# A change to a kernel

A Trainium2 kernel in Tile. Each change is traced through the code before it is run; then its result is given, and at the end why.

## The reference

~~~python
import jax, jax.numpy as jnp
from jax import lax
import numpy as np
D_MODEL = 1024
BATCH = 1
SEQ = 1024
DEPTH = 1
N_HEADS = 8
HEAD_DIM = 64
ATTN_WIDTH = N_HEADS * HEAD_DIM
IDX_HEADS = 8
IDX_DIM = 64
TOPK_MAX = 256
Q_BLOCK = 128
CONV_CH = 512
CONV_WIDTH = 31
D_FF = -(-8 * D_MODEL // (3 * 256)) * 256
N_MOD = 6
EPS = 1e-6
kernel_name = "hybrid_dsa_conformer_gated_block"
def _in_split_sizes():
    return [ATTN_WIDTH, ATTN_WIDTH, ATTN_WIDTH,
            IDX_HEADS * IDX_DIM, IDX_DIM, IDX_HEADS,
            2 * CONV_CH, D_MODEL, D_MODEL]
def rmsnorm(x, g):
    xf = x.astype(jnp.float32)
    y = xf * lax.rsqrt(jnp.mean(xf * xf, axis=-1, keepdims=True) + EPS) * g.astype(jnp.float32)
    return y.astype(x.dtype)
def layernorm(x, g, b):
    xf = x.astype(jnp.float32)
    mu = jnp.mean(xf, axis=-1, keepdims=True)
    var = jnp.mean(jnp.square(xf - mu), axis=-1, keepdims=True)
    y = (xf - mu) * lax.rsqrt(var + EPS) * g.astype(jnp.float32) + b.astype(jnp.float32)
    return y.astype(x.dtype)
def modulate(h, shift, scale):
    return h * (1.0 + scale[:, None, :]) + shift[:, None, :]
def dsa_attention(q, k, v, q_idx, k_idx, w_idx):
    B, S = q.shape[0], q.shape[1]
    topk = min(TOPK_MAX, S // 4)
    n_blocks = S // Q_BLOCK
    f32 = jnp.float32
    slopes = jnp.exp2(-8.0 * jnp.arange(1, N_HEADS + 1, dtype=f32) / N_HEADS)
    key_pos = jnp.arange(S)
    k_idx32 = k_idx.astype(f32)
    gather = jax.vmap(lambda arr, ix: arr[ix])
    def one_block(i):
        start = i * Q_BLOCK
        qb = lax.dynamic_slice_in_dim(q, start, Q_BLOCK, axis=1).astype(f32)
        qib = lax.dynamic_slice_in_dim(q_idx, start, Q_BLOCK, axis=1).astype(f32)
        wb = lax.dynamic_slice_in_dim(w_idx, start, Q_BLOCK, axis=1).astype(f32)
        q_pos = start + jnp.arange(Q_BLOCK)
        idx_logits = jnp.einsum('btjd,bsd->btjs', qib, k_idx32) * (IDX_DIM ** -0.5)
        score = jnp.einsum('btj,btjs->bts', wb, jax.nn.relu(idx_logits))
        causal = key_pos[None, :] <= q_pos[:, None]
        score = jnp.where(causal[None], score, -jnp.inf)
        _, sel = lax.top_k(score, topk)
        k_sel = gather(k, sel).astype(f32)
        v_sel = gather(v, sel).astype(f32)
        s = jnp.einsum('bthd,btkhd->bhtk', qb, k_sel) * (HEAD_DIM ** -0.5)
        dist = (q_pos[None, :, None] - sel).astype(f32)
        s = s - slopes[None, :, None, None] * dist[:, None]
        valid = sel <= q_pos[None, :, None]
        s = jnp.where(valid[:, None], s, -jnp.inf)
        p = jax.nn.softmax(s, axis=-1)
        out = jnp.einsum('bhtk,btkhd->bthd', p, v_sel)
        return out.astype(q.dtype)
    outs = lax.map(one_block, jnp.arange(n_blocks))
    return jnp.transpose(outs, (1, 0, 2, 3, 4)).reshape(B, S, N_HEADS * HEAD_DIM)
def conformer_conv(u, w_dw, b_dw, ln_g, ln_b):
    a, g = jnp.split(u, 2, axis=-1)
    z = a * jax.nn.sigmoid(g)
    z = lax.conv_general_dilated(z, w_dw, window_strides=(1,), padding=[(CONV_WIDTH - 1, 0)],
                                 dimension_numbers=('NWC', 'WIO', 'NWC'),
                                 feature_group_count=CONV_CH) + b_dw
    z = layernorm(z, ln_g, ln_b)
    return jax.nn.silu(z)
def setup_inputs(seed: int = 0) -> dict:
    key = jax.random.key(seed)
    ks = jax.random.split(key, 20)
    n_in = sum(_in_split_sizes())
    def nrm(k, shape, fan_in, gain=1.0):
        return jax.random.normal(k, shape, jnp.float32) * (gain * fan_in ** -0.5)
    def gain_vec(k, shape):
        return 1.0 + 0.02 * jax.random.normal(k, shape, jnp.float32)
    def small(k, shape):
        return 0.02 * jax.random.normal(k, shape, jnp.float32)
    return {
        "x": jax.random.normal(ks[0], (BATCH, SEQ, D_MODEL), jnp.float32),
        "c": jax.random.normal(ks[1], (BATCH, D_MODEL), jnp.float32),
        "norm_mix_g": gain_vec(ks[2], (DEPTH, D_MODEL)),
        "w_in": nrm(ks[3], (DEPTH, D_MODEL, n_in), D_MODEL),
        "w_dw": nrm(ks[4], (DEPTH, CONV_WIDTH, 1, CONV_CH), CONV_WIDTH),
        "b_dw": small(ks[5], (DEPTH, CONV_CH)),
        "conv_ln_g": gain_vec(ks[6], (DEPTH, CONV_CH)),
        "conv_ln_b": small(ks[7], (DEPTH, CONV_CH)),
        "w_attn_proj": nrm(ks[8], (DEPTH, ATTN_WIDTH, D_MODEL), ATTN_WIDTH),
        "w_conv_proj": nrm(ks[9], (DEPTH, CONV_CH, D_MODEL), CONV_CH),
        "w_out": nrm(ks[10], (DEPTH, D_MODEL, D_MODEL), D_MODEL),
        "norm_ffn_g": gain_vec(ks[11], (DEPTH, D_MODEL)),
        "w_ffn_in": nrm(ks[12], (DEPTH, D_MODEL, 2 * D_FF), D_MODEL),
        "w_ffn_out": nrm(ks[13], (DEPTH, D_FF, D_MODEL), D_FF),
        "w_ada": nrm(ks[14], (DEPTH, D_MODEL, N_MOD * D_MODEL), D_MODEL, 0.5),
        "b_ada": small(ks[15], (DEPTH, N_MOD * D_MODEL)),
        "norm_final_g": gain_vec(ks[16], (D_MODEL,)),
    }
def reference(x, c, norm_mix_g, w_in, w_dw, b_dw, conv_ln_g, conv_ln_b, w_attn_proj,
              w_conv_proj, w_out, norm_ffn_g, w_ffn_in, w_ffn_out, w_ada, b_ada, norm_final_g):
    B, S, _ = x.shape
    split_at = list(np.cumsum(_in_split_sizes())[:-1])
    c_act = jax.nn.silu(c)
    for l in range(DEPTH):
        mod = c_act @ w_ada[l] + b_ada[l]
        sh_m, sc_m, g_m, sh_f, sc_f, g_f = jnp.split(mod, N_MOD, axis=-1)
        h = modulate(rmsnorm(x, norm_mix_g[l]), sh_m, sc_m)
        proj = h @ w_in[l]
        q, k, v, qi, ki, wi, u, ga, gb = jnp.split(proj, split_at, axis=-1)
        q = q.reshape(B, S, N_HEADS, HEAD_DIM)
        k = k.reshape(B, S, N_HEADS, HEAD_DIM)
        v = v.reshape(B, S, N_HEADS, HEAD_DIM)
        qi = qi.reshape(B, S, IDX_HEADS, IDX_DIM)
        wi = wi * (IDX_HEADS ** -0.5)
        y_attn = dsa_attention(q, k, v, qi, ki, wi) @ w_attn_proj[l]
        y_conv = conformer_conv(u, w_dw[l], b_dw[l], conv_ln_g[l], conv_ln_b[l]) @ w_conv_proj[l]
        merged = jax.nn.sigmoid(ga) * y_attn + jax.nn.sigmoid(gb) * y_conv
        x = x + g_m[:, None, :] * (merged @ w_out[l])
        h = modulate(rmsnorm(x, norm_ffn_g[l]), sh_f, sc_f)
        a, b = jnp.split(h @ w_ffn_in[l], 2, axis=-1)
        x = x + g_f[:, None, :] * ((jax.nn.silu(a) * b) @ w_ffn_out[l])
    return rmsnorm(x, norm_final_g)
_drawn_inputs = setup_inputs
def setup_inputs(seed=0):
    import zlib
    import numpy as np
    out = dict(_drawn_inputs(seed))
    spreads = {}
    factors = {'norm_mix_g': 5.052,
     'b_dw': 8.0,
     'conv_ln_g': 24.801,
     'conv_ln_b': 25.67,
     'norm_ffn_g': 8.0,
     'norm_final_g': 8.029}
    for name, (base, spread) in spreads.items():
        noise = np.random.default_rng([zlib.crc32(name.encode()), seed]).standard_normal(out[name].shape)
        drawn = base * np.exp(spread * noise) if base else spread * noise
        out[name] = __import__('jax').numpy.asarray(drawn.astype(out[name].dtype))
    for name, factor in factors.items():
        out[name] = (out[name] * factor).astype(out[name].dtype)
    return out
~~~

## The kernel

This version passes the check below. Parts that the changes do not touch are left out, as marked.

~~~python
import itertools
import numpy as np
from collections import deque
from contextlib import ExitStack
import concourse.bass as bass
import concourse.tile as tile
from concourse import mybir
from concourse.masks import make_identity
from concourse._compat import with_exitstack
# ... lines 10 to 15 stand in the diff
DRAM = bass.MemoryType.DRAM
P = 128
S = 1024
D = 1024
KC = 8
NH = 8
TB = 8
DFF = 2816
NF = DFF // P
CW = 31
EPS = 1e-6
BIG = 1.0e30
TOPK = 256
RSQRT_MAGIC = float(0x5F3759DF)
C_Q, C_K, C_V, C_QI, C_KI = 0, 512, 1024, 1536, 2048
C_UA, C_UG, C_GA, C_GB = 2120, 2632, 3144, 4168
@with_exitstack
def block_kernel(ctx, tc, x, c, norm_mix_g, w_in, w_dw, b_dw, conv_ln_g, conv_ln_b, w_attn_proj,
                 w_conv_proj, w_out, norm_ffn_g, w_ffn_in, w_ffn_out, w_ada, b_ada, norm_final_g, out):
    nc = tc.nc
    v_ = nc.vector
    s_ = nc.scalar
    g_ = nc.gpsimd
    x = x[0]
    out = out[0]
    w_in = w_in[0]
    w_ffn_in = w_ffn_in[0]
    w_ffn_out = w_ffn_out[0]
    w_ada = w_ada[0]
    w_ap = w_attn_proj[0]
    w_cp = w_conv_proj[0]
    w_o = w_out[0]
    uid = [0]
    def nm(base):
        uid[0] += 1
        return f"{base}_{uid[0]}"
    cpool = ctx.enter_context(tc.tile_pool(name="cpool", bufs=1))
    wpool = ctx.enter_context(tc.tile_pool(name="wpool", bufs=2))
    hpool = ctx.enter_context(tc.tile_pool(name="hpool", bufs=2))
    ps1 = ctx.enter_context(tc.tile_pool(name="ps1", bufs=2, space=PSUM))
    dpool = ctx.enter_context(tc.tile_pool(name="dpool", bufs=1, space=DRAM))
    def pool(stack, name, side="left"):
        return stack.enter_context(tc.tile_pool(name=name, bufs=1, side=side, reuse_waits="tile"))
    def cst(shape, name, dt=F32):
        return cpool.tile(shape, dt, name=name, tag=name)
    def H(name):
        return hpool.tile([P, KC, 2, 512], F32R, name=nm(name), tag="H")
    def pj():
        return ps1.tile([P, 512], F32, name=nm("pj"), tag="pj", bufs=2)
    def pt():
        return ps1.tile([P, 512], F32, name=nm("pt"), tag="pt", bufs=2)
    def pv():
        return ps1.tile([P, 512], F32, name=nm("pv"), tag="pv", bufs=1)
    def qk():
        return ps1.tile([P, 512], F32, name=nm("qk"), tag="qk", bufs=3)
    def dram(name, shape):
        return dpool.tile(list(shape), F32, name=name, tag=name)
    ident = cst([P, P], "ident")
    make_identity(nc, ident)
    ones = cst([P, 1], "ones")
    g_.memset(ones, 1.0)
    def rsqrt(dst, src, n, scale):
        v = cpool.tile([P, n], F32, name=nm("rv"), tag=f"rv{n}", bufs=2)
        hv = cpool.tile([P, n], F32, name=nm("rh"), tag=f"rh{n}", bufs=2)
        tmp = cpool.tile([P, n], F32, name=nm("rs"), tag=f"rs{n}", bufs=2)
        v_.tensor_scalar(v, src, scale, EPS, op0=ALU.mult, op1=ALU.add)
        v_.tensor_scalar(dst.bitcast(I32), v.bitcast(I32), 1, None, op0=ALU.logical_shift_right)
        v_.tensor_scalar(hv, src, -0.5 * scale, -0.5 * EPS, op0=ALU.mult, op1=ALU.add)
        v_.tensor_scalar(dst.bitcast(I32), dst.bitcast(I32), -1.0, RSQRT_MAGIC, op0=ALU.mult, op1=ALU.add)
        for _ in range(3):
            if n == 1:
                v_.scalar_tensor_tensor(tmp, dst, hv, dst, op0=ALU.mult, op1=ALU.mult)
            else:
                v_.tensor_tensor(tmp, hv, dst, op=ALU.mult)
                v_.tensor_tensor(tmp, tmp, dst, op=ALU.mult)
            v_.scalar_tensor_tensor(dst, tmp, 1.5, dst, op0=ALU.add, op1=ALU.mult)
    def after(ins, prev):
        tc.add_manual_dep(ins.ins, prev.ins.name,
                          mybir.DependencyInfo(mybir.DependencyClass.NoSync, mybir.DependencyReason.DATA),
                          reason="order")
    lo_eng = [g_]
    def split_w(st, view, places=None, eng=None):
        hi, lo = places or [wpool.tile([P, 1024], F32R, name=nm(t), tag=t, bufs=2) for t in ("wh", "wl")]
# ... lines 99 to 101 left out
    def load_wcols(w, n0, m=P, nk=KC, places=None, st=None, eng=None):
        if st is None:
            st = wpool.tile([P, 1024], F32, name=nm("ws"), tag="ws", bufs=2)
# ... lines 105 to 124 left out
    cols = cst([P, nrow], "cols")
    dwc = cst([P, CW * 4], "dwc")
# ... lines 127 to 133 left out
    v_.tensor_scalar(ln_half, ln_half, 0.5, None, op0=ALU.mult)
# ... lines 135 to 137 left out
    cact = cst([P, KC], "cact")
    c_col = cols[:, off["c"] : off["c"] + KC]
    s_.activation(cact, c_col, AF.Tanh, scale=0.5)
    v_.scalar_tensor_tensor(cact, cact, 1.0, c_col, op0=ALU.add, op1=ALU.mult)
    v_.tensor_scalar(cact, cact, 0.5, None, op0=ALU.mult)
    mods = cst([P, 48], "mods")
    def norm_tiles(xt, junk):
        n = len(xt)
        ss = cpool.tile([P, n], F32, name=nm("ss"), tag=f"ss{n}", bufs=2)
        rst = cpool.tile([P, n], F32, name=nm("rst"), tag=f"rst{n}", bufs=2)
        for i, t in enumerate(xt):
            s_.activation(junk(i), t, AF.Square, accum_out=ss[:, i : i + 1])
        rsqrt(rst, ss, n, 1.0 / D)
        return rst
    def c_wide(pl):
        t = pl.tile([P, KC, 32], F32, name=nm("c32"), tag="c32", bufs=1)
        g_.memset(t, 0.0)
# ... lines 155 to 158 left out
    sG = cst([P, KC], "sG")
    first_w = []
    with tc.tile_pool(name="start", bufs=1) as st_pool:
        xs, pieces = [], []
        def T(name, tag, bufs, shape=(P, 1024)):
            return st_pool.tile(list(shape), F32, name=nm(name), tag=tag, bufs=bufs)
# ... lines 165 to 200 left out
        def prep_mod(q4):
# ... lines 202 to 215 left out
            ks = slice(2 * q4, 2 * q4 + 2)
# ... lines 217 to 238 left out
            prep_mod(q4)
            prep_h(q4, 0)
            prep_h(q4, 1)
            if q4:
                mm_first(2 * q4 - 2)
                mm_first(2 * q4 - 1)
        mm_first(6)
        mm_first(7)
    def hview(tiles, half, k):
        d = tiles[half][:, k] if not isinstance(tiles[half], list) else tiles[half][k]
        if isinstance(d, tuple):
            return d
        return d[:, 0, :], d[:, 1, :]
    def mm_block(w, rhs, evac, m=P, nk=KC, halves=(0, 1), bank=pj):
        wh, wl = w
        for half in halves:
            p_ = bank()
            for k in range(nk):
                hh, hl = hview(rhs, half, k)
                nc.tensor.matmul(p_[:m], wh[:, k, :], hh, start=(k == 0), stop=False)
                nc.tensor.matmul(p_[:m], wh[:, k, :], hl, start=False, stop=False)
                nc.tensor.matmul(p_[:m], wl[:, k, :], hh, start=False, stop=(k == nk - 1))
            evac(half, p_)
    def mm_steps(load, rhs, evac, m=P, nk=KC, side=0):
        wh, wl = load()
        for half in range(2):
            p_ = pj()
            for k in range(nk):
                hh, hl = hview(rhs, half, k)
                nc.tensor.matmul(p_[:m], wh[:, k, :], hh, start=(k == 0), stop=False)
                nc.tensor.matmul(p_[:m], wh[:, k, :], hl, start=False, stop=False)
                nc.tensor.matmul(p_[:m], wl[:, k, :], hh, start=False, stop=(k == nk - 1))
                if k == nk - 1:
                    evac(half, p_)
                yield
        run_side(side)
    def proj(n0, evac, m=P, side=0, places=None):
        return mm_steps(lambda: load_wcols(w_in, n0, m, places=places), h0, evac, m, side=side)
    fillq = deque()
    owed = [0.0]
    soon = []
    def step():
        if next(fillq[0], fillq) is fillq:
            fillq.popleft()
            return False
        for e in list(soon):
            e[0] -= 1
            if e[0] == 0:
                soon.remove(e)
                e[1]()
        return True
    def fill(n):
        owed[0] += n
        while owed[0] >= 1.0 and fillq:
            if step():
                owed[0] -= 1.0
        if not fillq:
            owed[0] = 0.0
    def drain(gen=None):
        while fillq and (gen is None or gen in fillq):
            step()
        while soon:
            soon.pop(0)[1]()
    def cyc(fs):
        i = 0
        while True:
            yield fs[i % len(fs)]()
            i += 1
    def hs(half):
        return slice(half * 512, half * 512 + 512)
    tstack, astack = ExitStack(), ExitStack()
    tpool = pool(tstack, "tpool")
    c32 = c_wide(tpool)
    apool = pool(astack, "apool", "right")
    def QT(name, shape=(P, 1024), dt=F32R):
        return tpool.tile(list(shape), dt, name=nm(name), tag="qt", bufs=12)
    def HT(name, tag, bufs):
        return tpool.tile([P, 512], F32, name=nm(name), tag=tag, bufs=bufs)
    PCOLS = {2: 768, 3: 512, 4: 640, 5: 768, 6: 896, 7: 1024}
    def PB(name, tb):
# ... lines 319 to 325 stand in the diff
        return dwc[:, j * 4 + cc : j * 4 + cc + 1]
    rows_d = {seg: dram(f"modrow{seg}", (KC, P)) for seg in (2, 5)}
    def rest_mod():
        for a in (2, 4):
            pm = pv()
            def load(k):
                ts = [AT("mst", t, (P, 1024), bufs=2 if t == "PT" else 1) for t in (("PT", "o"), ("PT", "cz"))[k % 2]]
                for i, t in enumerate(ts):
                    nc.sync.dma_start(t, w_ada[k * P : (k + 1) * P, (a + i) * D : (a + i + 1) * D])
                return ts
            ahead = [load(0), load(1)]
            yield
            yield
            for k in range(KC):
                ts = ahead.pop(0)
                for j in range(4):
                    nc.tensor.matmul(pm[32 * j : 32 * j + 32, :], c32[:, k, :], ts[j // 2][:, hs(j % 2)],
                                     start=(k == 0), stop=(k == KC - 1))
                if k + 2 < KC:
                    ahead.append(load(k + 2))
                yield
            r_ = HT("mr", "sg", 3)
            s_.activation(r_, pm, AF.Copy)
            yield
            pc = pt()
            for n in range(4):
                nc.tensor.transpose(pc[:, n * P : (n + 1) * P], r_[:, n * P : (n + 1) * P], ident)
            ms = slice(a * 8, a * 8 + 16)
            four = lambda t, o: t[:, o : o + 16].rearrange("p (j n) -> p j n", j=4)
            v_.tensor_tensor(four(mods, a * 8), pc.rearrange("p (n j z) -> p j n z", n=4, j=4)[:, :, :, 0],
                             four(cols, off["b_ada"] + a * 8), op=ALU.add)
            yield
        mrows.extend(rows_d)
    def mod_rows():
        for seg in mrows:
            pm = pt()
            nc.tensor.transpose(pm[:KC, :P], mods[:, seg * 8 : seg * 8 + 8], ident)
            r_ = HT("mrow", "sg", 3)[:KC, :P]
            s_.activation(r_, pm[:KC, :P], AF.Copy, scale=0.5 if seg == 2 else 1.0)
            nc.scalar.dma_start(rows_d[seg], r_)
    mrows = []
    def conv_pool(cc, z, y, lo, hi, prs, prev):
        after(g_.tensor_scalar(y[:, lo:hi], z[:, lo:hi], tap(cc, CW - 1), col("b_dw", cc), op0=ALU.mult, op1=ALU.add),
              prev)
        yield
        for sft in range(1, CW):
            a = max(lo, sft)
            pr = prs(sft)
            g_.tensor_scalar(pr[:, : hi - a], z[:, a - sft : hi - sft], tap(cc, CW - 1 - sft), 0.0,
                             op0=ALU.mult, op1=ALU.add)
            g_.tensor_tensor(y[:, a:hi], y[:, a:hi], pr[:, : hi - a], op=ALU.add)
            yield
        nc.sync.dma_start(y_d[cc][:, lo:hi], y[:, lo:hi])
        yield
    rest = rest_mod()
    def side_work():
        yield from rest
    sides = [side_work()]
    def run_side(n):
        for _ in range(n):
            next(sides[0], None)
    y_d = [dram(f"y{i}", (P, S)) for i in range(4)]
    z_d = [dram(f"z{i}", (P, S)) for i in range(4)]
    zs = []
    for cc in range(4):
        sg = [HT("usig", "sg", 3) for _ in range(2)]
        z = QT("z", dt=F32)
        def evac_g(half, p_):
            s_.activation(sg[half], p_, AF.Tanh, scale=0.5)
        def evac_a(half, p_):
            v_.scalar_tensor_tensor(z[:, hs(half)], sg[half], 1.0, p_, op0=ALU.add, op1=ALU.mult)
        if cc == 0:
            w_next = load_wcols(w_in, C_UG + P, places=[QT("wq") for _ in range(2)])
            for ev, pp in zip((evac_g, evac_a), first_p):
                for half in range(2):
                    ev(half, pp[half])
        else:
            for n0, ev in ((C_UG, evac_g), (C_UA, evac_a)):
                if cc == 1 and n0 == C_UG:
                    fillq.append(mm_steps(lambda: w_next, h0, ev, side=SU))
                else:
                    places = [QT("wq") for _ in range(2)] if cc == 1 else None
# ... lines 408 to 412 left out
    def conv_tiles(cc):
        z, y = AT("cz", "cz", (P, 1024)), AT("cy", "cy", (P, 1024))
        nc.sync.dma_start(z, z_d[cc])
        return z, y
    def dconv(cc, z, y, end=S, prev=None):
        first = v_.tensor_scalar(y[:, :end], z[:, :end], tap(cc, CW - 1), col("b_dw", cc), op0=ALU.mult, op1=ALU.add)
        if prev is not None:
            after(first, prev)
# ... lines 421 to 427 left out
    KHH = QT("KHH")
    KLL = QT("KLL")
    wiT = QT("wiT", (8, 1024), F32)
# ... lines 431 to 439 left out
    wi = cst([P, TB, 8], "wi")
    fillq.append(proj(C_KI, evac_ki, m=72, side=1))
    drain()
    def stack_q(half, p_, r, q, scale):
        sl = hs(half)
        o = 64 - r
        s_.activation(q[r : r + 64, sl], p_[r : r + 64, :], AF.Copy, scale=scale)
        v_.scalar_tensor_tensor(q[o : o + 64, sl], p_[r : r + 64, :], scale, q[r : r + 64, sl].bitcast(F32),
                                op0=ALU.mult, op1=ALU.subtract)
    def parts(L):
        return [(0, L)] if L <= 512 else [(0, L // 2), (L // 2, L)]
# ... lines 451 to 457 left out
    def proj_qi(jb):
        QSI[jb] = qs = [QT("QSI") for _ in range(2)]
# ... lines 460 to 464 left out
    sgb_d = [dram(f"sgb{i}", (P, S)) for i in range(KC)]
    o_d = [dram(f"o{i}", (P, S)) for i in range(4)]
    q_d = [dram(f"q{i}", (P, S)) for i in range(KC)]
    def gate(n0, dst, side=0):
        def evac(half, p_):
            sg = HT("gsig", "sg", 3)
            s_.activation(sg, p_, AF.Tanh, scale=0.5)
            nc.scalar.dma_start(dst[:, hs(half)], sg)
        return proj(n0, evac, side=side)
    QS, KH, KL, VT = {}, {}, {}, {}
    def proj_q(p):
        QS[p] = qs = [QT("QS") for _ in range(2)]
        def evac_q(half, p_):
            for a in range(2):
                stack_q(half, p_, a * 64, qs[a], 2.0 ** (2 * p + a - 2))
        yield from proj(C_Q + p * P, evac_q)
    def proj_k(p):
        KH[p], KL[p] = kh, kl = [[QT(n) for _ in range(2)] for n in ("KH", "KL")]
        def evac_k(half, p_):
            sl = hs(half)
            for a in range(2):
                r = a * 64
                hh, ll = kh[a], kl[a]
                s_.activation(hh[r : r + 64, sl], p_[r : r + 64, :], AF.Copy)
                v_.tensor_tensor(ll[r : r + 64, sl], p_[r : r + 64, :], hh[r : r + 64, sl].bitcast(F32),
                                 op=ALU.subtract)
                for t_ in (hh, ll):
                    nc.sync.dma_start(t_[64 - r : 128 - r, sl].bitcast(F32), t_[r : r + 64, sl].bitcast(F32))
        yield from proj(C_K + p * P, evac_k)
    def proj_v(p):
        VT[p] = vt = [QT("V", (P, 4, 2, 2, 64)) for _ in range(2)]
        v32s = []
        def evac_v(half, p_):
            v32 = HT("v32", "sg", 3)
            s_.activation(v32, p_, AF.Copy)
            v32s.append(v32)
        def turn(half):
            v32 = v32s[half]
            t_ = pt()
            for i in range(4):
                nc.tensor.transpose(t_[:, i * P : (i + 1) * P], v32[:, i * P : (i + 1) * P], ident)
            tv = t_.rearrange("p (c h d) -> p c h d", c=4, h=2)
            s_.activation(vt[half][:, :, :, 0, :], tv, AF.Copy)
            v_.tensor_tensor(vt[half][:, :, :, 1, :], tv, vt[half][:, :, :, 0, :].bitcast(F32), op=ALU.subtract)
        for i, _ in enumerate(proj(C_V + p * P, evac_v)):
            yield
            if i == KC + 3:
                turn(0)
        soon.append([6, lambda: turn(1)])
    def gb(n, side=0):
        return gate(C_GB + n * P, sgb_d[n], side)
    qis = [proj_qi(jb) for jb in range(4)]
    fillq += qis + [proj_q(0), proj_k(0), proj_v(0)]
    fillq += [gate(C_GA + n * P, sga_d[n], SB) for n in range(KC)] + [gb(n, SB) for n in range(4)]
    fill(8)
    p_ = pt()
    for tb in range(TB):
        nc.tensor.transpose(p_[:, tb * 8 : tb * 8 + 8], wiT[0:8, tb * P : (tb + 1) * P], ident[0:8, 0:8])
    v_.tensor_scalar(wi, p_[:, :64].rearrange("p (a b) -> p a b", b=8), 8.0 ** -0.5, None, op0=ALU.mult)
    for jb in range(4):
        drain(qis[jb])
        for tb in range(2, TB):
            L = (tb + 1) * P
            if tb % 2:
                run_side(SI)
            for a in range(2):
                j = jb * 2 + a
                r = PB("relu", tb)
                for t_, c0, c1 in qk_mm(QSI[jb][a], KHH, KLL, tb):
                    s_.activation(r[:, c0:c1], t_[:, : c1 - c0], AF.Relu, scale=64.0 ** -0.5)
                if j == 0:
                    v_.tensor_scalar(M[tb], r[:, :L], wi[:, tb, 0:1], None, op0=ALU.mult)
                else:
                    v_.scalar_tensor_tensor(M[tb], r[:, :L], wi[:, tb, j : j + 1], M[tb], op0=ALU.mult, op1=ALU.add)
                fill(RI)
    for tb in range(2, TB):
        dsl = M[tb][:, tb * P : (tb + 1) * P]
        last_m = g_.affine_select(dsl, dsl, pattern=[[-1, P]], compare_op=ALU.is_ge, fill=-BIG, base=0,
                                  channel_multiplier=1)
    for _ in rest:
# ... lines 545 to 555 stand in the diff
    for _ in sides[0]:
        pass
    mod_rows()
    gz, gy = (AT(t, "PT", (P, 1024), bufs=2) for t in ("gz", "gy"))
    nc.sync.dma_start(gz, z_d[3])
    for lo in (0, 512):
        for _ in conv_pool(3, gz, gy, lo, lo + 512, lambda i: AT("pr", ("osh", "yl")[i % 2], (P, 512)), last_m):
            pass
# ... lines 564 to 594 stand in the diff
        else:
# ... lines 596 to 632 stand in the diff
    def ln_load(half, i):
        yls[half, i] = yl = AT("yl", "yl", (P, 4, P)) if i % 2 else HT("yl", "sg", 3).rearrange("p (a b) -> p a b", a=4)
        tb = half * 4 + i
        for cc in range(4):
            nc.sync.dma_start(yl[:, cc, :], y_d[cc][:, tb * P : (tb + 1) * P])
    def ln_stats(half, i):
        if i == 0:
            zn[half] = [AT("zn", t, (P, 1024)) for t in ("cy", "cz")]
        yl = yls[half, i]
        t_ = pt()
        for cc in range(4):
            nc.tensor.transpose(t_[:, cc * P : (cc + 1) * P], yl[:, cc, :], ident)
        zv = zn[half][i // 2][:, (i % 2) * 512 : (i % 2) * 512 + 512]
        s_.activation(zv, t_, AF.Copy)
        st6 = cpool.tile([P, 6], F32, name=nm("st6"), tag="st6", bufs=2)
        mv = cpool.tile([P, 2], F32, name=nm("mv"), tag="mv", bufs=2)
        rs = cpool.tile([P, 1], F32, name=nm("rsd"), tag="rsd", bufs=2)
        v_.bn_stats(st6, zv)
        v_.bn_aggr(mv, st6)
        rsqrt(rs, mv[:, 1:2], 1, 1.0)
        v_.tensor_scalar(zv, zv, mv[:, 0:1], rs, op0=ALU.subtract, op1=ALU.mult)
    def ln_back(half, cc):
        t_ = pt()
        for i in range(4):
            o0 = (i % 2) * 512 + cc * P
            nc.tensor.transpose(t_[:, i * P : (i + 1) * P], zn[half][i // 2][:, o0 : o0 + P], ident)
        c32, th = HT("c32", "sg", 3), AT("th", "yl", (P, 512))
        s_.activation(c32, t_, AF.Identity, scale=col("ln_g", cc), bias=col("ln_b", cc))
        s_.activation(th, t_, AF.Tanh, scale=col("ln_g", cc), bias=col("ln_b", cc))
        v_.scalar_tensor_tensor(c32, th, 1.0, c32, op0=ALU.add, op1=ALU.mult)
        nc.scalar.dma_start(c_d[cc][:, hs(half)], c32)
    packs = ([[0], [1, 3], [2]], [[0], [1], [2], [3], [4], [5, 7], [6]])
    pairs = [{} for _ in range(4)]
    groups = [dict(p=p, a=a, half=half) for p in range(4) for a in range(2) for half in range(2)]
# ... lines 667 to 672 stand in the diff
            g_.memset(pair["sums"], 0.0)
        if "pr" not in g:
            if g["half"] == 0:
                t0, t1 = PB("P", 2), PB("P", 3)
                g["pr"] = {0: t0[:, 0:128], 1: t0[:, 128:384], 2: t0[:, 384:768], 3: t1}
            else:
                g["pr"] = {t: PB("P", t) for t in range(4, 8)}
        init = 3.0e38
        res = qk_mm(QS[p][a], KH[p][a], KL[p][a], tb)
        for i, (t_, c0, c1) in enumerate(res):
            m = pair["mins"][:, tb, a, i : i + 1]
            ttr = v_.tensor_tensor_reduce(t_[:, : c1 - c0], t_[:, : c1 - c0], M[tb][:, c0:c1],
                                          -(2.0 ** -(2 * p + a + 1)), init, op0=ALU.add, op1=ALU.min, accum_out=m)
            first_ttr.append(ttr)
            init = m
        for i, (t_, c0, c1) in enumerate(res):
            s_.activation(g["pr"][tb][:, c0:c1], t_[:, : c1 - c0], AF.Exp, scale=-1.0, bias=m,
                          accum_out=pair["sums"][:, tb, a, i : i + 1])
    def turn_pack(g, pk):
        t_ = pt()
        q0 = 0
        where = {}
        for cch in pk:
            where[cch] = q0
            for tb in range(g["half"] * 4, g["half"] * 4 + 4):
                if tb >= cch:
                    nc.tensor.transpose(t_[:, q0 : q0 + P], g["pr"][tb][:, cch * P : (cch + 1) * P], ident)
                    q0 += P
        PT = AT("PT", "PT", (P, 2, 512), F32R, 2)
        s_.activation(PT[:, 0, :q0], t_[:, :q0], AF.Copy)
        v_.tensor_tensor(PT[:, 1, :q0], t_[:, :q0], PT[:, 0, :q0].bitcast(F32), op=ALU.subtract)
        return PT, where
    def pv_pack(g, pk, PT, where):
        p, a, half, pair = g["p"], g["a"], g["half"], pairs[g["p"]]
        last = pk is packs[half][-1]
        if pk is packs[half][0]:
            g["acc"] = pv()
        acc = g["acc"]
        for cch in pk:
            n = min(4, half * 4 + 4 - cch) * P
            lhs = VT[p][cch // 4][:, cch % 4, a, :, :]
            for e in range(2):
                nc.tensor.matmul(acc[:, 512 - n :], lhs, PT[:, e, where[cch] : where[cch] + n],
                                 start=(cch == 0 and e == 0), stop=(last and cch == pk[-1] and e == 1))
        if last:
            r = a * 64
            if "o" not in pair:
                pair["o"] = AT("o", "o", (P, 1024))
            o = pair["o"]
            t2 = AT("osh", "osh", (P, 512))
            os = o[r : r + 64, hs(half)]
            s_.activation(t2[r : r + 64, :], acc[64 - r : 128 - r, :], AF.Copy)
            s_.activation(os, acc[r : r + 64, :], AF.Copy)
            v_.tensor_tensor(os, os, t2[r : r + 64, :], op=ALU.add)
    def pair_sums(p):
        inv = cpool.tile([P, TB, 2], F32, name=nm("inv"), tag="inv", bufs=2)
        sums = pairs[p]["sums"]
        v_.tensor_tensor(inv, sums[:, :, :, 0], sums[:, :, :, 1], op=ALU.add)
        v_.reciprocal(inv, inv)
        pairs[p]["invr"] = []
        for half in range(2):
            invr = HT("invr", "sg", 3) if half else AT("invr", "osh", (P, 512))
            v_.tensor_copy(invr.rearrange("p (t h d) -> p t h d", t=4, h=2),
                           inv[:, half * 4 : half * 4 + 4, :].unsqueeze(3).to_broadcast([P, 4, 2, 64]))
            pairs[p]["invr"].append(invr)
    def pair_end(p, half):
        o, invr = pairs[p]["o"], pairs[p]["invr"][half]
        t_ = pt()
        for i in range(4):
            nc.tensor.transpose(t_[:, i * P : (i + 1) * P], invr[:, i * P : (i + 1) * P], ident)
        v_.tensor_tensor(o[:, hs(half)], o[:, hs(half)], t_, op=ALU.mult)
        if p < 3 and half:
            nc.scalar.dma_start(o_d[p], o)
    mT = [None, None]
    cT = [[], []]
    def split_c(half, cc):
        if half and mT[1] is None:
            mT[1] = H("mT")
        cl = AT("cl", ("cy", "cz")[cc % 2], (P, 512))
        nc.sync.dma_start(cl, c_d[cc][:, hs(half)])
        if half:
            hi, lo = (mT[1][:, 2 * cc + e, 0, :] for e in range(2))
        else:
            d = QT("cT", (P, 2, 512))
            hi, lo = d[:, 0, :], d[:, 1, :]
        s_.activation(hi, cl, AF.Copy)
        v_.tensor_tensor(lo, cl, hi.bitcast(F32), op=ALU.subtract)
# ... lines 760 to 763 left out
    def conv_steps(n):
        if n == 0:
            mT[0] = H("mT")
        sgb = AT("sgb", ("cy", "cz")[n % 2], (P, 1024))
# ... lines 768 to 787 left out
    def split_o(p, half, place):
# ... lines 789 to 793 left out
        if isinstance(place, str):
            d = AT("oT", place, (P, 2, 512), F32R, bufs=2 if place == "PT" else 1)
            hi, lo = d[:, 0, :], d[:, 1, :]
        else:
            hi, lo = (AT("oT", t, (P, 512), F32R) for t in place)
# ... lines 799 to 807 left out
    def tick(p, weight=1):
        nonlocal point
        point += 1
        fill(rate * weight)
# ... lines 812 to 815 left out
    for tb in range(4):
        unit(groups[0], tb)
        fill(2)
    for gi, g in enumerate(groups):
        p, half = g["p"], g["half"]
        if g["a"] == 0 and half == 0:
# ... lines 822 to 825 left out
            if p == 0:
                z2, y2 = conv_tiles(2)
                sides[0] = itertools.chain(*(conv_pool(2, z2, y2, lo, lo + 512, lambda i: AT("pr", "yl", (P, 512)), last_m)
# ... lines 829 to 832 left out
        nxt = deque()
        if gi + 1 < len(groups):
# ... lines 835 to 837 left out
            nxt += [(g1, g1["half"] * 4 + i) for i in range(4)]
        npk = len(packs[half])
        for i, pk in enumerate(packs[half]):
            turned = turn_pack(g, pk)
            tick(p)
            while nxt and nxt[0][1] % 4 < unit_at[half][i]:
                unit(*nxt.popleft())
# ... lines 845 to 856 left out
    while held:
        fill(4)
        pv_pack(*held.popleft())
    while later:
        fill(4)
# ... lines 862 to 866 left out
    sF = cst([P, KC], "sF")
# ... lines 868 to 871 left out
    def load_wrows(w, k, hi, lo, grow):
        st = wpool.tile([P, 1024], F32, name=nm("ws"), tag="ws", bufs=2)
        nc.sync.dma_start(st, w[k * P : (k + 1) * P, :])
        after(v_.tensor_tensor(st, st, grow, op=ALU.mult), last_o[0])
        s_.activation(hi, st, AF.Copy)
        g_.tensor_tensor(lo, st, hi.bitcast(F32), op=ALU.subtract)
    def load_row(dst, seg):
        nc.sync.dma_start(dst, rows_d[seg].rearrange("a b -> (a b)").unsqueeze(0).to_broadcast([P, D]))
    def quarter(name):
        return gpool.tile([P, 4, 2, 512], F32R, name=nm(name), tag="qr", bufs=3)
    def E8(name, dt=F32R):
        return gpool.tile([P, 2, 1024], dt, name=nm(name), tag="e8", bufs=1)
    grow_m = AT("gm", "o", (P, 1024))
# ... lines 885 to 887 left out
    def load_ap(n):
        return load_wcols(w_ap, n * P, P, 4, st=None if n % 2 else AT("wsp", "P2", (P, 512)))
    w_next = load_ap(0)
    for n in range(KC):
        t_ = AT("sga", ("cy", "cz")[n % 2], (P, 1024))
        nc.sync.dma_start(t_, sga_d[n])
        sga = [t_[:, hs(half)] for half in range(2)]
        q = [AT("q", t, (P, 512)) for t in ("osh", "yl")]
# ... lines 896 to 907 left out
        if n == 7:
            wo[n] = [wpool.tile([P, 1024], F32R, name=nm(t), tag=t, bufs=2) for t in ("wh", "wl")]
# ... lines 910 to 920 left out
    def F4(name, shape=(P, 2, 512), dt=F32):
        return fpool.tile(list(shape), dt, name=nm(name), tag="f4", bufs=7)
    def mm_rows(dst, stat, w, first, last):
        sh, sl = stat
        for i, (a, b) in enumerate(((sh, w[0]), (sh, w[1]), (sl, w[0]))):
            for nh in range(2):
                nc.tensor.matmul(dst[nh], a, b[:, hs(nh)], start=(first and i == 0), stop=(last and i == 2))
    d_wo = cyc([qk, qk, qk, pj, pj])
    x2_d = [dram(f"x2{i}", (P, D)) for i in range(TB)]
# ... lines 930 to 940 left out
    def wo_turn(tb, xn):
        half, i = tb // 4, tb % 4
        h32 = F4("h32", (P, KC, P))
        for kk in range(2):
# ... lines 945 to 952 left out
            if half == 0:
                ks, ts_ = slice(kk * 4, kk * 4 + 4), slice(i * P, (i + 1) * P)
# ... lines 955 to 962 left out
    for tb in range(TB):
# ... lines 964 to 986 left out
    def stage_w(c0):
        st = wpool.tile([P, 1024], F32, name=nm("ws"), tag="ws", bufs=2)
        nc.sync.dma_start(st.rearrange("p (k m) -> p k m", m=P), w_ffn_in[:, c0 : c0 + P].rearrange("(k p) m -> p k m", p=P))
        return st[:, 0:512], st[:, 512:1024]
    def W2(name, tag):
        return wpool.tile([P, 2, 512], F32, name=nm(name), tag=tag, bufs=2)
# ... lines 993 to 995 left out
    def prod(bank, a, b, first=True):
        for k in range(4):
            ks = slice(k * P, (k + 1) * P)
            bh, bl = b[:, k, 0, :], b[:, k, 1, :]
            nc.tensor.matmul(bank, a[:, 0, ks], bh, start=(first and k == 0), stop=False, skip_group_check=True)
# ... lines 1001 to 1018 left out
        v_.tensor_tensor(e0, b, e1, op=ALU.add)
# ... lines 1020 to 1040 left out
        v_.tensor_tensor(g0, b, e1, op=ALU.add)
        b = next(d_ffn)
        prod(b, r["S3"], T3)
        v_.tensor_tensor(g1, b, g0, op=ALU.add)
        v_.tensor_tensor(e1, b, e1, op=ALU.add)
        b = next(d_ffn)
        prod(b, r["S4"], B22)
        v_.tensor_tensor(g0, b, g0, op=ALU.add)
        s_.activation(g0, g0, AF.Silu)
        v_.tensor_tensor(g1, g1, g0, op=ALU.mult)
        b = next(d_ffn)
        prod(b, r["A22"], T4)
        v_.tensor_tensor(e1, b, e1, op=ALU.add)
        v_.tensor_tensor(e0, e0, e1, op=ALU.mult)
# ... lines 1055 to 1062 left out
        v_.tensor_tensor(g0, w, g0, op=ALU.add)
        prod(u, r["S3"], T3, False)
        s_.activation(g1, u, AF.Copy)
        v_.tensor_tensor(g1, w, g1, op=ALU.add)
# ... lines 1067 to 1070 left out
        v_.tensor_tensor(g0, b, g0, op=ALU.add)
        s_.activation(g0, g0, AF.Silu)
        v_.tensor_tensor(g1, g1, g0, op=ALU.mult)
        prod(u, r["A22"], T4, False)
        v_.tensor_tensor(e0, u, e0, op=ALU.mult)
# ... lines 1076 to 1081 left out
        v_.tensor_tensor(s1, a21, a22, op=ALU.add)
        v_.tensor_tensor(s2, s1, a11, op=ALU.subtract)
        v_.tensor_tensor(s3, a11, a21, op=ALU.subtract)
        v_.tensor_tensor(s4, a12, s2, op=ALU.subtract)
# ... lines 1086 to 1094 left out
        v_.tensor_tensor(b11, b12, b11, op=ALU.subtract)
        v_.tensor_tensor(b12, b22, b12, op=ALU.subtract)
        v_.tensor_tensor(b22, b22, b11, op=ALU.subtract)
        v_.tensor_tensor(b21, b21, b22, op=ALU.subtract)
        for op, t in (("T1", b11), ("T3", b12), ("T2", b22), ("T4", b21)):
            nc.scalar.dma_start(tb_d[op][j], t)
    for n in range(NPRE):
        r = st_[n] = {}
        r["a"] = stage_w(order[n] * P)
        for i, nme in enumerate(("A11", "A12")):
            r[nme] = split_a(r["a"][i], g_)
# ... lines 1106 to 1110 left out
    def split_t(dst, src, ts_, eng):
        s_.activation(dst[:, :, 0, ts_], src, AF.Copy)
        t = eng.tensor_tensor(dst[:, :, 1, ts_], src, dst[:, :, 0, ts_].bitcast(F32), op=ALU.subtract)
        if eng is v_:
# ... lines 1115 to 1117 left out
    for i in range(4):
        ts_ = slice(i * P, (i + 1) * P)
        u, v = h2b[i][:, 0:4, :], h2b[i][:, 4:8, :]
        b11, b21 = ([h2a[:, o : o + 4, e, ts_].bitcast(F32) for e in range(2)] for o in (0, 4))
        split_t(B22, v, ts_, g_)
        split_t(T1, u, ts_, v_)
        t_op(v_.tensor_tensor(v, v, u, op=ALU.subtract))
        split_t(T2, v, ts_, v_)
        t_op(v_.tensor_tensor(u, v, b11[0], op=ALU.subtract))
        t_op(v_.tensor_tensor(u, u, b11[1], op=ALU.subtract))
        split_t(T3, u, ts_, g_)
        for e in range(2):
            t_op(v_.scalar_tensor_tensor(v, v, -1.0 if e == 0 else 1.0, b21[e], op0=ALU.mult, op1=ALU.add))
        split_t(T4, v, ts_, g_)
    def split_in(n, *names):
# ... lines 1133 to 1135 left out
        for nme in names:
# ... lines 1137 to 1140 left out
            r[nme] = split_a(src, g_ if n < NPRE and nme in ("S3", "S4", "A22") else v_)
    for n in range(NF):
        if n < NPRE:
            st_[n].pop("a")
# ... lines 1145 to 1183 left out
    def mm3(bank, hi, lo, i, first, last):
        ts_ = slice(i * P, (i + 1) * P)
        nc.tensor.matmul(bank, hi[:, 0, ts_], hi[:, 1, :], start=first, stop=False)
# ... lines 1187 to 1201 left out
    ssq = cst([P, TB, 2], "ssq")
    def sq(y, tb, nh, eng=None):
        jk = F4("jk", (P, 512))
        after(s_.activation(jk, y, AF.Square, accum_out=ssq[:, tb, nh : nh + 1]), last_hi[0])
        (eng or g_).tensor_tensor(y, y, gfin[:, hs(nh)], op=ALU.mult)
    def finish(tb0, n, ys, last=False, first=None):
        ss = cpool.tile([P, n], F32, name=nm("ssf"), tag=f"ss{n}", bufs=2)
        rs = cpool.tile([P, n], F32, name=nm("rsf"), tag=f"rst{n}", bufs=2)
        ins = v_.tensor_tensor(ss, ssq[:, tb0 : tb0 + n, 0], ssq[:, tb0 : tb0 + n, 1], op=ALU.add)
        if first:
            after(ins, first[0])
        rsqrt(rs, ss, n, 1.0 / D)
        for i in range(n):
            tb = tb0 + i
            for nh in range(2):
# ... lines 1217 to 1219 left out
                else:
                    s_.activation(y, y, AF.Copy, scale=rs[:, i : i + 1])
# ... lines 1222 to 1224 left out
    def gated(y, tb, nh):
        g_.tensor_tensor(y, y, gate_f[:, hs(nh)], op=ALU.mult)
        xr = F4("xr", (P, 512))
        nc.sync.dma_start(xr, x2_d[tb][:, hs(nh)])
        g_.tensor_tensor(y, y, xr, op=ALU.add)
# ... lines 1230 to 1241 left out
        v_.tensor_tensor(y, p[i], y, op=ALU.add)
# ... lines 1243 to 1280 left out
        v_.tensor_tensor(y, p[i], y, op=ALU.add)
# ... lines 1282 to 1285 left out
    def last_mm(bs):
        for j, (hi, lo) in enumerate(parts_):
# ... lines 1288 to 1298 left out
    finish(0, 4, [(s1b[:, i, :], e5[:, i, :]) for i in range(4)], first=last_y)
    last_mm((2,))
    last_evac(2)
    for i in range(2):
        finish(4 + i, 1, [(y21[i], y22[i])], first=last_y)
# ... lines 1304 to 1324 left out
~~~

## The check

Each version is built for the chip and then run in the instruction-level simulator with its race detector on. The run must end, and the outputs must be finite and agree with the reference within bounds. A version can fail by a data race, a semaphore race, a deadlock, NaN or inf, wrong values, a read of memory that it has not written, or a refusal by the build. The simulator fills memory that was never written with NaN and refuses most reads of bytes that still belong to an earlier tile. Tile gives a tile its slot at its first write; tiles of one tag take their slots in the order in which the code first writes them, while other ready work may be reordered; a deadlock over slots is found when the kernel is built.

## Change 1, to the kernel above

~~~diff
--- before.py
+++ after.py
@@ -10,6 +10,7 @@
 F32 = mybir.dt.float32
 F32R = mybir.dt.float32r
 I32 = mybir.dt.int32
+BF16 = mybir.dt.bfloat16
 AF = mybir.ActivationFunctionType
 ALU = mybir.AluOpType
 PSUM = bass.MemoryType.PSUM
@@ -319,7 +320,10 @@
         return apool.tile([P, PCOLS[tb]], F32, name=nm(name), tag=f"P{tb}", bufs=1)
     def AT(name, tag, shape, dt=F32, bufs=1):
         return apool.tile(list(shape), dt, name=nm(name), tag=tag, bufs=bufs)
-    M = [apool.tile([P, (tb + 1) * P], F32, name=f"M{tb}", tag=f"M{tb}") for tb in range(TB)]
+    MW = [apool.tile([P, max(tb + 1, tb // 6 * 8) * P], F32, name=f"M{tb}", tag=f"M{tb}") if tb else None
+          for tb in range(TB)]
+    M = [MW[tb][:, : (tb + 1) * P] if tb else MW[1][:, P : 2 * P] for tb in range(TB)]
+    g_.memset(MW[6][:, 7 * P :], -BIG)
     NEARLY, NPOOL, SU, SI, SB, RI = 2, 1, 2, 1, 3, 1.4
     RA, S3, SP = 42.0, 58, 2
     def tap(cc, j):
@@ -545,11 +549,8 @@
         pass
     DD = apool.tile([P, 1024], F32, name="DD", tag="cz", bufs=1)
     g_.iota(DD, pattern=[[1, 1024]], base=-896, channel_multiplier=-1, allow_small_or_imprecise_dtypes=True)
-    for tb in range(2):
-        L = (tb + 1) * P
-        v_.tensor_copy(M[tb], DD[:, (7 - tb) * P : 1024])
-        dsl = M[tb][:, tb * P : L]
-        g_.affine_select(dsl, dsl, pattern=[[-1, P]], compare_op=ALU.is_ge, fill=-BIG, base=0, channel_multiplier=1)
+    v_.tensor_copy(M[1], DD[:, 6 * P : 1024])
+    g_.affine_select(M[0], M[0], pattern=[[-1, P]], compare_op=ALU.is_ge, fill=-BIG, base=0, channel_multiplier=1)
     for cc in range(NEARLY):
         dconv(cc, zs[cc], AT("cy", "cy", (P, 1024)))
     drain()
@@ -564,31 +565,28 @@
     blks = [2, 3, 4, 5, 6, 7]
     nb = len(blks)
     nd = 4
+    WIDE = 1024
+    BOUND = float(WIDE - 2 * TOPK + 1)
     F = [cst([P, nb], f"F{i}") for i in range(2)]
     cnt = cst([P, nb], "cnt")
     mk = cst([P, nb], "mk", I32)
     v_.memset(F[0], 0.0)
-    def count(i, op, thr):
+    def count(i, op, thr, each=0.0, jk=None):
         tb = blks[i]
-        jk = PB("jk", tb)
-        v_.tensor_scalar(jk[:, : (tb + 1) * P], M[tb], thr[:, i : i + 1], 0.0, op0=op, op1=ALU.add,
+        jk = PB("jk", tb) if jk is None else jk
+        v_.tensor_scalar(jk[:, : (tb + 1) * P], M[tb], thr[:, i : i + 1], each, op0=op, op1=ALU.add,
                          accum_out=cnt[:, i : i + 1])
     cur = 0
     for it in range(32):
         bit = 31 - it
         mult = -1.0 if bit == 31 else float(2 ** bit)
         for i in range(nd, nb):
+            jk = apool.tile([P, WIDE], BF16, name=nm("jka"), tag=f"P{blks[i]}", bufs=1)
+            s_.activation(jk, MW[blks[i]], AF.Sign, scale=-1.0, bias=F[cur][:, i : i + 1], accum_out=cnt[:, i : i + 1])
+        for i in range(nd):
             L = (blks[i] + 1) * P
-            jk = PB("jka", blks[i])
-            s_.activation(jk[:, :L], M[blks[i]], AF.Sign, scale=-1.0, bias=F[cur][:, i : i + 1],
-                          accum_out=cnt[:, i : i + 1])
-        for i in range(nd):
-            count(i, ALU.is_ge, F[cur])
-        v_.tensor_scalar(mk[:, :nd], cnt[:, :nd], float(TOPK), mult, op0=ALU.is_lt, op1=ALU.mult)
-        for i in range(nd, nb):
-            L = (blks[i] + 1) * P
-            v_.tensor_scalar(mk[:, i : i + 1], cnt[:, i : i + 1], float(L - 2 * TOPK + 1), mult,
-                             op0=ALU.is_gt, op1=ALU.mult)
+            count(i, ALU.is_lt, F[cur], (BOUND + 0.5 + TOPK - 1 - L) / L)
+        v_.tensor_scalar(mk, cnt, BOUND, mult, op0=ALU.is_gt, op1=ALU.mult)
         f, n = F[cur].bitcast(I32), F[1 - cur].bitcast(I32)
         if bit > 0:
             v_.scalar_tensor_tensor(n, mk, 1 << (bit - 1), f, op0=ALU.bitwise_xor, op1=ALU.bitwise_xor)
@@ -596,37 +594,39 @@
             v_.tensor_tensor(n, mk, f, op=ALU.bitwise_xor)
         cur = 1 - cur
     V = F[cur]
-    nxt = cst([P, nb], "nxt")
+    least = cst([P, nb], "nxt")
     sel = cst([P, nb], "sel")
-    for i in range(nd, nb):
+    rem = cst([P, nb], "rem")
+    eq, cum = QT("eq", dt=F32), QT("cum", dt=F32)
+    def settle():
+        for i in range(nd, nb):
+            tb = blks[i]
+            L = (tb + 1) * P
+            count(i, ALU.is_gt, V, jk=cum)
+            up, up2 = eq, cum
+            v_.tensor_scalar(up[:, :L], M[tb], V[:, i : i + 1], 2.0 * BIG, op0=ALU.is_le, op1=ALU.mult)
+            v_.tensor_tensor_reduce(up2[:, :L], up[:, :L], M[tb], 1.0, 3.0e38, op0=ALU.add, op1=ALU.min,
+                                    accum_out=least[:, i : i + 1])
+        tl = slice(nd, nb)
+        v_.tensor_scalar(sel[:, tl], cnt[:, tl], float(TOPK), None, op0=ALU.is_ge)
+        v_.tensor_tensor(least[:, tl], least[:, tl], sel[:, tl], op=ALU.mult)
+        v_.tensor_scalar(sel[:, tl], cnt[:, tl], float(TOPK), None, op0=ALU.is_lt)
+        v_.tensor_tensor(V[:, tl], V[:, tl], sel[:, tl], op=ALU.mult)
+        v_.tensor_tensor(V[:, tl], V[:, tl], least[:, tl], op=ALU.add)
+    def block_mask(i):
         tb = blks[i]
-        L = (tb + 1) * P
-        count(i, ALU.is_gt, V)
-        up = PB("up", tb)
-        up2 = AT("up2", "o", (P, 1024))
-        v_.tensor_scalar(up[:, :L], M[tb], V[:, i : i + 1], 2.0 * BIG, op0=ALU.is_le, op1=ALU.mult)
-        v_.tensor_tensor_reduce(up2[:, :L], up[:, :L], M[tb], 1.0, 3.0e38, op0=ALU.add, op1=ALU.min,
-                                accum_out=nxt[:, i : i + 1])
-    tl = slice(nd, nb)
-    v_.tensor_scalar(sel[:, tl], cnt[:, tl], float(TOPK), None, op0=ALU.is_ge)
-    v_.tensor_tensor(nxt[:, tl], nxt[:, tl], sel[:, tl], op=ALU.mult)
-    v_.tensor_scalar(sel[:, tl], cnt[:, tl], float(TOPK), None, op0=ALU.is_lt)
-    v_.tensor_tensor(V[:, tl], V[:, tl], sel[:, tl], op=ALU.mult)
-    v_.tensor_tensor(V[:, tl], V[:, tl], nxt[:, tl], op=ALU.add)
-    for i in range(nb):
-        count(i, ALU.is_gt, V)
-    rem = cst([P, nb], "rem")
-    v_.tensor_scalar(rem, cnt, float(-TOPK), None, op0=ALU.add)
-    for i, tb in enumerate(blks):
+        if i == nd:
+            settle()
+        count(i, ALU.is_gt, V, jk=cum)
+        v_.tensor_scalar(rem[:, i : i + 1], cnt[:, i : i + 1], float(-TOPK), None, op0=ALU.add)
         L = (tb + 1) * P
         dv = DD[:, (7 - tb) * P : 1024]
-        eq = PB("eq", tb)
-        cum = AT("cum", "o", (P, 1024))
         v_.tensor_scalar(eq[:, :L], M[tb], V[:, i : i + 1], -1.0, op0=ALU.is_equal, op1=ALU.mult)
         v_.tensor_tensor_scan(cum[:, :L], eq[:, :L], eq[:, :L], 0.0, op0=ALU.add, op1=ALU.min)
         v_.scalar_tensor_tensor(eq[:, :L], cum[:, :L], rem[:, i : i + 1], eq[:, :L], op0=ALU.is_ge, op1=ALU.mult)
         v_.scalar_tensor_tensor(eq[:, :L], M[tb], V[:, i : i + 1], eq[:, :L], op0=ALU.is_le, op1=ALU.add)
         v_.scalar_tensor_tensor(M[tb], eq[:, :L], -BIG, dv, op0=ALU.mult, op1=ALU.add)
+    masks = {tb: i for i, tb in enumerate(blks)}
     c_d = [dram(f"c{i}", (P, S)) for i in range(4)]
     zn = {}
     yls = {}
@@ -667,6 +667,8 @@
     first_ttr = []
     def unit(g, tb):
         p, a, pair = g["p"], g["a"], pairs[g["p"]]
+        if tb in masks:
+            block_mask(masks.pop(tb))
         if not pair:
             for n in ("sums", "mins"):
                 pair[n] = cpool.tile([P, TB, 2, 2], F32, name=nm(n), tag=n, bufs=2)
~~~

### Trace

1. The hunks, in order.
- Adds the name `BF16`.
- `M` becomes views of new tiles `MW` (tags `M1` to `M7`); `M[0]` aliases `MW[1][:, 128:256]`; GpSimd sets `MW[6][:, 896:]` to `-BIG`.
- The loop building `M[0]` and `M[1]` shrinks to one copy and one `affine_select`.
- Bisection: `WIDE`, `BOUND`, `count` gains `each` and `jk`; ScalarE `Sign` runs over all of `MW[6]` and `MW[7]` into bf16 tiles of tags `P6`, `P7`; one compare writes all of `mk`.
- The refinement and mask code become `settle` and `block_mask`, on two tiles `eq`, `cum` of tag `qt`.
- `unit` calls `block_mask` at the first use of each `tb` from 2 to 7.

2. Widths of `MW`. `max(tb + 1, tb // 6 * 8) * P` gives 256, 384, 512, 640, 768 for tb 1 to 5, then max(7, 8) = 1024 for tb 6 and 1024 for tb 7. `apool` gains 512 bytes per partition for `M6` and loses 512 for `M0`: no growth. The bf16 `jka` tile is 2048 bytes, below `PCOLS[6]` = 896 × 4 = 3584, so tags `P6` and `P7` keep their size. Columns 896 to 1023 of `MW[6]` are written by the new memset before any `Sign` reads them, and `M[6]` never covers them.

3. The alias `M[0]`. `DD[p, j]` = j − 896 − p. `M[1]` receives columns 768 to 1023, so `M[1][p, s]` = s − 128 − p. Its right half, s = 128 + u, holds u − p. The old `M[0]` copied columns 896 onward: u − p as well, with the same causal fill. One `affine_select` on `M[0]` therefore masks the diagonal block of `M[1]` and yields the old `M[0]`. `blks` starts at 2, so neither view is rewritten later.

4. The ScalarE count. For a row of width W with `lt` entries below f, `gt` above and none equal, the accumulated `Sign(f − M)` is lt − gt = W − 2·gt. The old test for tb 6 was cnt > 896 − 511 = 385. The 128 pad entries of −1e30 lie below any realistic threshold and add 128: 385 + 128 = 513 = `BOUND` (1024 − 512 + 1). For tb 7 the bound was 513 already. The bf16 output holds only −1, 0, 1, which are exact, and `accum_out` is the fp32 `cnt`. The Trainium skill, "ScalarE activation tables: per-element evaluation and per-set limits", states that the accumulator adds the fp32 results and that bf16 operands are allowed.

5. The VectorE count: what does `each` do? The call is `tensor_scalar(jk, M[tb], thr, each, op0=op, op1=ALU.add, accum_out=cnt)`. The passing code passes 0.0, which cannot tell the candidate meanings apart. The constant is `(BOUND + 0.5 + TOPK - 1 - L) / L` = (768.5 − L)/L. It assumes that `each` is added to every element before summation, so cnt = lt + 768.5 − L = 768.5 − ge. Then cnt > 513 means ge < 255.5, which is the old `cnt < TOPK`. Values: L = 384 gives 1.0013, 512 gives 0.5010, 640 gives 0.2008, 768 gives 0.00065. The margin of 0.5 is far above fp32 summation error, at most about 768 × 3e-5 = 0.023.

6. The other meaning. A plain `tensor_scalar` applies `op1` and the second scalar per element, as `rsqrt` does with `scale, EPS`. With `accum_out`, the printed call names only two ops, and the sum needs a reduction op. If `op1` serves as that reduction and the second scalar is applied once, then cnt = lt + each. For tb 2, lt ≤ 384, so cnt ≤ 385 < 513 and `mk` is always 0; for tb 3, cnt ≤ 512.5, likewise. On that reading `F` collects 0x7FFFFFFF: trip 0 gives 0x40000000, trip 1 gives 0x60000000, and the last gives a NaN pattern in `V`. The Trainium skill does not say which meaning holds, and no printed line fixes it. The printed call supports step 5 through its form: `each` sits in the slot that every other two-op `tensor_scalar` applies per element. The point stays open as a risk.

7. Neighbours on VectorE. The single `mk` write reads `cnt` columns 0 to 3 from VectorE and 4, 5 from ScalarE; all are tracked tile accesses, so Tile emits the waits. The next trip's `Sign` reads `F[1 - cur]` after the xor and rewrites `cnt` after `mk` has read it. After 32 trips `cur` is 0 and `V` = `F[0]`. The removed blocks carry no explicit waits.

8. Order of `block_mask`. Group 0 (half 0) calls `unit` for tb 0 to 3, which fires masks i = 0, 1. Group 1 (half 1) reaches tb 4, 5, 6, 7 through `g1["half"] * 4 + i` from a deque, in rising order. `settle` fires at `i == nd` = 4, tb 6, before `M[6]` or `M[7]` is overwritten; it counts both columns 4 and 5 itself and changes only `V[:, 4:6]`. Each `block_mask` then writes `cnt[:, i]` and `rem[:, i]` before reading them. In `block_mask`, `cum` is first junk for `count`, then the scan output; `eq[:, :L]` is written before the scan reads it. Each mask precedes the `tensor_tensor_reduce` reading `M[tb]` in the same `unit` call. The rename to `least` frees `nxt`, which the main loop rebinds as a deque.

9. `DD` now lives longer: does tag `cz` block? `DD` has `tag="cz", bufs=1` and is last read in `block_mask(5)` at tb 7 of group 1. `conv_tiles(2)` takes the next `cz` tile when g is group 0, with a `nc.sync.dma_start(z, ...)` that must follow the release of `DD`. That load is written in the code before the units for tb 4 to 7. A cycle needs those units to depend on `z2`. They read `QS[0]`, `KH[0]`, `KL[0]`, `M`, `DD`, `eq`, `cum`; the printed consumers of `z2` are the GpSimd `conv_pool` ops, ending in `y_d[2]`. Those ops take `yl` tiles, which the printed `unit`, `turn_pack` and `pv_pack` do not use. Other ready work may be reordered past the waiting load. Parts of lines 822 to 856, which place these calls, are left out.

10. Slots of tag `qt` (12). At the bisection the printed live set for pair 0 is `QS` 2, `KH`/`KL` 4, `VT` 2: 8 tiles. `eq` and `cum` make 10. `cum` is first written by `count`, then `eq`, at tb 2 of group 0, and both are released after tb 7. Projections for pair 1 need further slots, 2 free at first; their placement is in left-out lines. They come after `cum` and `eq` in code order unless `fill(2)` starts them during tb 0 and 1, and two steps each reach at most the first tile pair. Dropping `up2` and `cum` from tag `o` only removes users of that slot.

11. Weighing. No printed line shows a fault that is certain. Ranked risks: first, the meaning of `each` in step 6, which would corrupt the thresholds for tb 2 to 5 and end in wrong values or NaN; second, a slot cycle through `cz` or `qt`, found at build. The riskiest new access is `count(i, ALU.is_lt, F[cur], ...)` feeding the shared compare; `v_.tensor_scalar(mk, cnt, BOUND, mult, op0=ALU.is_gt, ...)` closes it under the per-element reading, with 768.5 − ge > 513 matching ge < 256. The forecast is a pass, with modest confidence.

Verdict before the run: it passes the check (chance of passing: 56 in 100).

### Result

The version produced NaN or inf.

~~~text
NonfiniteError: F0_3192 has 128 nonfinite elements, 100%
~~~

## Trying a fix

Step 6 holds: the message's 128 elements fill one `[P, 1]` threshold column. Without `each` per element, `mk` stays 0 for tb 2 and 3, and trip 7 writes 0x7F800000, inf, into `F[0]`. The offset must be added once per block, outside `count`.

~~~diff
--- before.py
+++ after.py
@@ -571,9 +571,12 @@
     cnt = cst([P, nb], "cnt")
     mk = cst([P, nb], "mk", I32)
+    rem = cst([P, nb], "rem")
+    for i in range(nd):
+        v_.memset(rem[:, i : i + 1], BOUND + 0.5 + TOPK - 1 - (blks[i] + 1) * P)
     v_.memset(F[0], 0.0)
-    def count(i, op, thr, each=0.0, jk=None):
+    def count(i, op, thr, jk=None):
         tb = blks[i]
         jk = PB("jk", tb) if jk is None else jk
-        v_.tensor_scalar(jk[:, : (tb + 1) * P], M[tb], thr[:, i : i + 1], each, op0=op, op1=ALU.add,
+        v_.tensor_scalar(jk[:, : (tb + 1) * P], M[tb], thr[:, i : i + 1], 0.0, op0=op, op1=ALU.add,
                          accum_out=cnt[:, i : i + 1])
     cur = 0
@@ -585,6 +588,6 @@
             s_.activation(jk, MW[blks[i]], AF.Sign, scale=-1.0, bias=F[cur][:, i : i + 1], accum_out=cnt[:, i : i + 1])
         for i in range(nd):
-            L = (blks[i] + 1) * P
-            count(i, ALU.is_lt, F[cur], (BOUND + 0.5 + TOPK - 1 - L) / L)
+            count(i, ALU.is_lt, F[cur])
+        v_.tensor_tensor(cnt[:, :nd], cnt[:, :nd], rem[:, :nd], op=ALU.add)
         v_.tensor_scalar(mk, cnt, BOUND, mult, op0=ALU.is_gt, op1=ALU.mult)
         f, n = F[cur].bitcast(I32), F[1 - cur].bitcast(I32)
@@ -597,5 +600,4 @@
     least = cst([P, nb], "nxt")
     sel = cst([P, nb], "sel")
-    rem = cst([P, nb], "rem")
     eq, cum = QT("eq", dt=F32), QT("cum", dt=F32)
     def settle():
~~~

`count` again passes 0.0, as in the version that passed. One add then gives lt + 768.5 − L = 768.5 − ge, exact in fp32, so the shared compare with 513 tests ge < 256. `rem` holds the offsets and is rewritten per block only after the bisection, so it takes no new space. The remaining risk is a fault in `settle` or `block_mask` that the early stop hid. A pass is likely. Chance of passing: 86 in 100.

The patched version passed the check.

The run confirms that the bisection stays finite and that `settle` and `block_mask` pass; the patched version was not run on a chip. The patch cures the fault and keeps the shared compare, giving up only the offset folded into `count` for one add per trip. "must be added once per block, outside `count`" is too strong: the earlier pair of compares needs no offset. The other `count` calls already pass 0.0.

## Why change 1 failed

The rule: in a `tensor_scalar` with `accum_out` and `op1=ALU.add`, the second scalar is not added to each element before the sum. It comes from the two runs taken together: the version that relied on the per-element sum diverged, and the one that passes 0.0 and adds the offset to `cnt` afterwards passed. They do not separate a scalar applied once from one left out. That `op1` itself is the reduction is inferred: the call names no other op for the sum.

Before the change the scalar was 0.0, which gives the same count under every reading.

The trace in hindsight. Step 6 derived the failing case and then favoured the other reading, while leaving the point open: "`each` sits in the slot that every other two-op `tensor_scalar` applies per element". It assumed that calls without `accum_out` fix the meaning of a call with it. The printed code leaned the other way: `tensor_tensor_reduce(..., init, op0=ALU.add, op1=ALU.min, accum_out=m)` reduces with `op1` from a start value given once. Step 11 ranked the risk first, yet rested its forecast of a pass on "the per-element reading", which no step had established.

Corrections:
- Step 11 says "tb 2 to 5". If the scalar is applied once, tb 5 has the right test: lt + 0.00065 > 513 means lt ≥ 513 of 768. For tb 4 the threshold is finite but wrong.

The slot cycle ranked second did not occur: the failing version and the patched version both built with the same `cz` and `qt` tiles.

To carry over. When a change puts a nonzero second scalar into a `tensor_scalar` with `accum_out`, compute the accumulated range with the scalar applied per element, applied once and left out. If one reading makes the later compare unreachable and only calls without `accum_out` support another, do not rest the forecast on that other reading.
